# A change to a kernel

A Trainium2 kernel in raw Bass. Each change is traced through the code before it is run; then its result is given, and at the end why.

## The inputs

From the reference program:

~~~python
D_MODEL = 1024
BATCH = 1
SEQ = 1024
DEPTH = 1
DEC_BATCH = 8
DEC_SEQ = 1
PAST_LEN = 2048
PAGE_SIZE = 128
HEAD_DIM = 64
N_HEADS_SB = 8
SB_WIDTH = N_HEADS_SB * HEAD_DIM
SB_BLOCK = 128
SB_BIAS_INIT = -6.0
DIL_CONFIGS = ((128, 1), (512, 4), (2048, 16))
N_DIL_GROUPS = len(DIL_CONFIGS)
HEADS_PER_GROUP = 4
DIL_GROUP_WIDTH = HEADS_PER_GROUP * HEAD_DIM
DIL_WIDTH = N_DIL_GROUPS * DIL_GROUP_WIDTH
IN_SPLITS = (SB_WIDTH,) * 3 + (DIL_WIDTH,) * 3 + (D_MODEL,) * 2
IN_WIDTH = sum(IN_SPLITS)
ROPE_THETA = 10000.0
RMS_EPS = 1e-6
N_EXPERTS = 64
N_EXPERT_GROUPS = 8
TOPK_GROUPS = 4
TOP_K = 8
D_EXPERT = 256
D_SHARED = 256
ROUTED_SCALE = 2.5
MOE_BLOCK_PROMPT = 128
MOE_BLOCK_SAMPLE = 8
kernel_name = 'hybrid_stickbreak_dilated_moe_step'
F32 = jnp.float32
_drawn_inputs = setup_inputs
def setup_inputs(seed: int = 0) -> dict:
    key = jax.random.key(seed)
    ks = iter(jax.random.split(key, 32))
    def nrm(shape, scale=1.0):
        return jax.random.normal(next(ks), shape, jnp.float32) * scale
    def gain(shape):
        return 1.0 + nrm(shape, 0.02)
    n_pages = PAST_LEN // PAGE_SIZE
    n_used = DEC_BATCH * n_pages
    n_pool = n_used + max(1, n_used // 4)
    inp = {}
    inp['x_prompt'] = nrm((BATCH, SEQ, D_MODEL))
    inp['x_sample'] = nrm((DEC_BATCH, DEC_SEQ, D_MODEL))
    inp['cache_sb_kv'] = nrm((DEPTH, n_pool, PAGE_SIZE, 2, N_HEADS_SB, HEAD_DIM))
    inp['page_table'] = jax.random.permutation(next(ks), n_pool)[:n_used].reshape(DEC_BATCH, n_pages).astype(jnp.int32)
    for g, (win, _) in enumerate(DIL_CONFIGS):
        inp['cache_win%d_kv' % g] = nrm((DEPTH, DEC_BATCH, min(win, PAST_LEN), 2, HEADS_PER_GROUP, HEAD_DIM))
    inp['norm1_g'] = gain((DEPTH, D_MODEL))
    inp['w_in'] = nrm((DEPTH, D_MODEL, IN_WIDTH), D_MODEL ** -0.5)
    inp['qn_g'] = gain((DEPTH, HEAD_DIM))
    inp['kn_g'] = gain((DEPTH, HEAD_DIM))
    inp['sb_bias'] = SB_BIAS_INIT + nrm((DEPTH, N_HEADS_SB), 0.1)
    inp['w_br_a'] = nrm((DEPTH, SB_WIDTH, D_MODEL), SB_WIDTH ** -0.5)
    inp['w_br_b'] = nrm((DEPTH, DIL_GROUP_WIDTH, D_MODEL), DIL_GROUP_WIDTH ** -0.5)
    inp['w_out'] = nrm((DEPTH, D_MODEL, D_MODEL), D_MODEL ** -0.5)
    inp['norm2_g'] = gain((DEPTH, D_MODEL))
    inp['w_router'] = nrm((DEPTH, D_MODEL, N_EXPERTS), D_MODEL ** -0.5)
    inp['router_bias'] = nrm((DEPTH, N_EXPERTS), 0.01)
    inp['w_e_gate'] = nrm((DEPTH, N_EXPERTS, D_MODEL, D_EXPERT), D_MODEL ** -0.5)
    inp['w_e_up'] = nrm((DEPTH, N_EXPERTS, D_MODEL, D_EXPERT), D_MODEL ** -0.5)
    inp['w_e_down'] = nrm((DEPTH, N_EXPERTS, D_EXPERT, D_MODEL), D_EXPERT ** -0.5)
    inp['w_s_gate'] = nrm((DEPTH, D_MODEL, D_SHARED), D_MODEL ** -0.5)
    inp['w_s_up'] = nrm((DEPTH, D_MODEL, D_SHARED), D_MODEL ** -0.5)
    inp['w_s_down'] = nrm((DEPTH, D_SHARED, D_MODEL), D_SHARED ** -0.5)
    return inp
def setup_inputs(seed=0):
    import zlib
    import numpy as np
    out = dict(_drawn_inputs(seed))
    spreads = {}
    factors = {'qn_g': 3.554, 'kn_g': 3.178}
    for name, (base, spread) in spreads.items():
        noise = np.random.default_rng([zlib.crc32(name.encode()), seed]).standard_normal(out[name].shape)
        drawn = base * np.exp(spread * noise) if base else spread * noise
        out[name] = __import__('jax').numpy.asarray(drawn.astype(out[name].dtype))
    for name, factor in factors.items():
        out[name] = (out[name] * factor).astype(out[name].dtype)
    return out
~~~

## The kernel

This version passes the check below. Parts that the changes do not touch are left out, as marked.

~~~python
import math
from contextlib import ExitStack
import numpy as np
import concourse.bass as bass
from concourse import mybir
ALU = mybir.AluOpType
ACT = mybir.ActivationFunctionType
F32 = mybir.dt.float32
F32R = mybir.dt.float32r
I32 = mybir.dt.int32
AX_X = mybir.AxisListType.X
P = 128
D = 1024
S = 1024
NS = 8
# ... lines 16 to 20 left out
HD = 64
SBH = 8
SBW = SBH * HD
WIN = (128, 512, 2048)
DIL = (1, 4, 16)
NG = 3
GH = 4
GW = GH * HD
# ... lines 29 to 55 left out
def build(nc, a, o):
# ... lines 57 to 74 left out
    with ExitStack() as ctx:
        sb = lambda name, shape, dt=F32: ctx.enter_context(nc.sbuf_tensor(name, shape, dt))
# ... lines 77 to 81 left out
        ident = sb("ident", [P, P])
# ... lines 83 to 99 left out
def phase_project(nc, a, o, sc, ident, turned):
# ... lines 101 to 103 left out
    NI = len(items)
# ... lines 105 to 118 left out
    with ExitStack() as ctx:
        sb = lambda name, shape, dt=F32: ctx.enter_context(nc.sbuf_tensor(name, shape, dt))
        sem = sc["semaphore"]
# ... lines 122 to 151 left out
        pT = ctx.enter_context(nc.psum_tensor("pT", [P, 2, 512], F32))
# ... lines 153 to 206 left out
        def stores(i):
# ... lines 208 to 212 left out
            if n in (1, 2):
                dst = (sb_prompt[0, 0, r0:r0 + P, n - 1] if t < NT - 1 else sb_sample[0, :, 0, n - 1])
# ... lines 215 to 231 left out
        with nc.Block() as block:
            @block.sync
            def _(sp):
# ... lines 235 to 250 left out
                sp.dma_start(ident[:, :], a["ident"]).then_inc(ident_in, 16)
# ... lines 252 to 254 left out
                sp.dma_start(qkgain[:, 0, :], a["qn_g"].broadcast_to([P, HD])).then_inc(rope_in, 16)
                sp.dma_start(qkgain[:, 1, :], a["kn_g"].broadcast_to([P, HD])).then_inc(rope_in, 16)
# ... lines 257 to 265 left out
                for i in range(NI):
                    t = items[i]["t"]
                    if plan[i]:
# ... lines 269 to 273 left out
                        for dst, c0, w in plan[i]:
                            sp.dma_start(dst, stage[:m, i % NSTAGE, c0:c0 + w]).then_inc(stored[i % NSTAGE], 16)
# ... lines 276 to 311 left out
            def _(act):
# ... lines 313 to 317 left out
                def split_w(u):
# ... lines 319 to 325 left out
                    act.activation(w_hi(u), w_raw(u), ACT.Copy).then_inc(w_hi_ready, 1)
# ... lines 327 to 332 left out
                def take_hT(t):
# ... lines 334 to 338 left out
                    act.activation(rawT(t), pH[:, :].rearrange("p (c t) -> p c t", t=P)[:, :, :m], ACT.Copy).then_inc(raw_ready, 1)
                    act.wait_ge(raw_ready, t + 1)
                    act.activation(hT_hi[:, :, t * P:t * P + m], rawT(t), ACT.Copy).then_inc(hi_ready, 1)
# ... lines 342 to 352 left out
                for i in range(NI + 3):
# ... lines 354 to 365 left out
                    if i < NI:
# ... lines 367 to 376 left out
                        act.activation(stage[:m, i % NSTAGE, :w], pP[:m, i % 4, :w], ACT.Copy, scale=scale).then_inc(stage_ready, 1)
                    j = i - 1
                    if 0 <= j < NI and items[j]["normed"]:
                        m = rows_of(items[j]["t"])
                        act.wait_ge(sqr_used, n_normed[j + 1])
                        act.activation(hrms[:m, :], hss[:m, :], ACT.Sqrt, scale=1.0 / HD, bias=eps[:m, :]).then_inc(hrms_ready, 1)
                    j = i - 3
                    if j >= 0 and items[j]["turned"]:
# ... lines 385 to 390 left out
                        act.activation(turned[:, TURN_BASE[n]:TURN_BASE[n] + 4, t * P:(t + 1) * P],
                                       pT[:, n_turned[j] % 2, :].rearrange("p (c t) -> p c t", t=P),
                                       ACT.Copy).then_inc(turn_copied, 1)
            @block.vector
            def _(dve):
                steps = [0]
                def chain(ins):
                    steps[0] += 1
                    ins.then_inc(dve_step, 1)
                    dve.wait_ge(dve_step, steps[0])
# ... lines 401 to 413 left out
                def norm(i):
# ... lines 415 to 419 left out
                    dve.tensor_reduce(hss[:m, :], sqr[:m, :].rearrange("p (h d) -> p h d", d=HD), AX_X, ALU.add).then_inc(sqr_used, 1)
# ... lines 421 to 441 left out
                def score_keys(n):
# ... lines 443 to 451 left out
                    dve.tensor_reduce(s_z[:, s, c * GP:(c + 1) * GP, :].rearrange("p a h -> p (a h)"),
                                      prod.rearrange("p a (h d) -> p (a h) d", d=HD), AX_X, ALU.add).then_inc(s_score_ready, 1)
# ... lines 454 to 521 left out
def phase_stick(nc, a, o, sc, ident, turned, oT):
    QC = 512
    R = 2
# ... lines 525 to 533 left out
    NI = len(items)
# ... lines 535 to 551 left out
    with ExitStack() as ctx:
        sb = lambda name, shape, dt=F32: ctx.enter_context(nc.sbuf_tensor(name, shape, dt))
        sem = sc["semaphore"]
# ... lines 555 to 558 left out
        before = sb("before", [P, P])
# ... lines 560 to 580 left out
        pO = ctx.enter_context(nc.psum_tensor("pO", [P, QC], F32))
# ... lines 582 to 600 left out
        pv_done = sem("p_pv_done")
# ... lines 602 to 621 left out
        with nc.Block() as block:
# ... lines 623 to 639 left out
            def _(dve):
                dve.wait_ge(consts_in, 64)
                dve.tensor_tensor(own_head[:, :], ident[:, 0:HH], ident[:, 32:32 + HH], ALU.add).then_inc(s_mask_ready, 1)
                for b in (2, 3):
                    dve.wait_ge(s_mask_ready, b - 1)
                    dve.tensor_tensor(own_head[:, :], own_head[:, :], ident[:, 32 * b:32 * b + HH], ALU.add).then_inc(s_mask_ready, 1)
                dve.wait_ge(s_mask_ready, 3)
                for i in range(-1, TICKS):
# ... lines 648 to 667 left out
                    if 0 <= j < NI and items[j]["last"]:
                        it = items[j]
                        dve.wait_ge(pv_done, j + 1)
                        dve.tensor_copy(oT[:, it["hp"], it["c"] * QC:(it["c"] + 1) * QC], pO[:, :]).then_inc(out_copied, 1)
# ... lines 672 to 706 left out
                    if s is not None:
# ... lines 708 to 710 left out
                        dve.tensor_tensor(s_part[:, s % 2, :].rearrange("p (h d) -> p h d", d=HD), s_out.rearrange("p (h d) -> p h d", d=HD),
                                          own_head[:, :].unsqueeze(2).broadcast_to([P, HH, HD]), ALU.mult).then_inc(s_folded, 1)
# ... lines 713 to 715 left out
            def _(pool):
# ... lines 717 to 724 left out
                for i in range(TICKS):
                    if i < NI:
# ... lines 727 to 734 left out
                        dst, old, s_ = later[:, kk], later[:, 1 - kk], soft[:, i % R]
# ... lines 736 to 764 left out
            def _(act):
# ... lines 766 to 768 left out
                act.activation(nones_r[:, :], nones[:, :], ACT.Copy).then_inc(nones_ready, 1)
                for i in range(-1, TICKS):
                    j = i - 2
                    if 0 <= j < NI:
                        off, h = items[j]["off"], 2 * items[j]["hp"]
                        act.wait_ge(sums_ready, j + 1)
                        if j >= R:
                            act.wait_ge(pv_done, j - R + 1)
                        for par in range(2):
                            last = act.activation(prob[:, j % R, par, off:], pZ[:, j % RZ, par, off:], ACT.Exp, bias=bias[:, h + par:h + par + 1])
# ... lines 779 to 798 left out
                    if 0 <= j < NI and not items[j]["last"]:
# ... lines 800 to 803 left out
                        act.activation(later_hi[:, kk, :, off:], later[:, kk, :, off:], ACT.Copy).then_inc(later_hi_ready, 1)
# ... lines 805 to 808 left out
            def _(pe):
# ... lines 810 to 812 left out
                for i in range(-1, TICKS):
                    j = i - 3
                    if 0 <= j < NI:
# ... lines 816 to 825 left out
                        for par in range(2):
                            last = pe.matmul(pO[64 * par:64 * par + 64, off:], v[:, it["kb"], (2 * it["hp"] + par) * HD:(2 * it["hp"] + par + 1) * HD],
                                             prob[:, j % R, par, off:], start=it["first"], stop=it["last"], skip_group_check=True)
                        last.then_inc(pv_done, 1)
                    j = i + 1
                    if j < NI:
# ... lines 832 to 834 left out
                        for par in range(2):
                            b = 64 * par
                            last = pe.matmul(pZ[:, j % RZ, par, it["off"]:], turned[b:b + 64, 4 + it["hp"], it["kb"] * P:(it["kb"] + 1) * P],
# ... lines 838 to 841 left out
                    if 0 <= j < NI:
# ... lines 843 to 847 left out
                        for par in range(2):
                            last = pe.matmul(pZ[:, j % RZ, par, off:], ntri[:, :], soft[:, j % R, par, off:], start=False, stop=True, skip_group_check=True)
                        if not it["first"] and prev < QC:
                            pe.wait_ge(later_lo_ready, n_kept[j])
                            for part in (later_hi, later_lo):
                                for par in range(2):
                                    last = pe.matmul(pZ[:, j % RZ, par, prev:], nones_r[:, :], part[:, 1 - it["kb"] % 2, par, prev:],
# ... lines 855 to 887 left out
def phase_windows(nc, a, o, sc, ident, turned, odT):
# ... lines 889 to 891 left out
    for r in range(STEP[2]):
        items.append(dict(g=2, r=r, b=0, nk=1))
    for part in range(2):
        for r in range(STEP[1]):
            items.append(dict(g=1, r=r, b=part, nk=2 if part else 1))
        for b in range(part * HALF, (part + 1) * HALF):
            items.append(dict(g=0, r=0, b=b, nk=2 if b else 1))
    NI = len(items)
    last_item = [max(i for i, it in enumerate(items) if it["g"] == 0 and it["b"] == t) for t in range(NT - 1)] + [NI]
    PW = GW + 2 * GH
    PR = 8
    ER = 3
    NR = NS * NG * GH
    NU = NS * NG
    caches = (a["cache_win0_kv"], a["cache_win1_kv"], a["cache_win2_kv"])
# ... lines 907 to 914 stand in the diff
        v = ap.rearrange("p (l r) -> p r l", r=STEP[it["g"]])
        return v[:, it["r"], first_block * P:(first_block + blocks) * P]
    def token_rows(ap, it, block):
        v = ap.rearrange("(l r) n -> r l n", r=STEP[it["g"]])
        return v[it["r"], block * P:(block + 1) * P, :]
    def tile_at(i, step):
        return [t for t in range(NT) if last_item[t] + step == i]
    with ExitStack() as ctx:
        sb = lambda name, shape, dt=F32: ctx.enter_context(nc.sbuf_tensor(name, shape, dt))
        sem = sc["semaphore"]
        band = sb("band", [P, 2 * P])
        pairs = sb("pairs", [P, P])
        v = sb("v_win", [P, 3, 2, GW])
# ... lines 928 to 933 stand in the diff
        wg = sb("wg", [P, 2, NG, GH])
        wd = sb("wd", [P, NG, GH])
        den = sb("den", [P, GH])
        part = sb("part", [P, NG, GW])
        mixed = sb("mixed", [P, 2, GW])
# ... lines 939 to 941 left out
        vals = sb("v_cache", [P, NS, NG, GW])
        new = sb("new_rows", [NS, 3 * DW])
        prod = sb("prod_win", [P, 2, GW])
        prodn = sb("prod_new", [NS, DW])
        z = sb("z_win", [P, NR])
        znew = sb("z_new", [NS, NG * GH])
        zt = sb("z_turned", [NR, P + 1])
        mde = sb("mde", [NR, 3])
        smax = sb("smax", [NR, 1])
        mden = sb("mden", [NS, NG * GH, 3])
        em = sb("em", [P, NS, NG * GH, NS])
        vnew = sb("v_new_part", [NS, NG, GW])
        s_packed = sb("packed_win", [NS, NG, GW + 2 * GH])
        pS = ctx.enter_context(nc.psum_tensor("pS_d", [P, 2, GH // 2, 2 * P], F32))
        pT = ctx.enter_context(nc.psum_tensor("pT_d", [P, GH * 2 * P], F32))
        pO = ctx.enter_context(nc.psum_tensor("pO_d", [P, 2, 512], F32))
        pM = ctx.enter_context(nc.psum_tensor("pM_d", [P, 512], F32))
        pX = ctx.enter_context(nc.psum_tensor("pX_win", [P, 512], F32))
        consts_in = sem("d_consts_in")
        v_in = [sem(f"d_v_in{i}") for i in range(3)]
        packed_out = [sem(f"d_packed_out{i}") for i in range(PR)]
        comb_in = [sem(f"d_comb_in{i}") for i in range(2)]
        s_ready = sem("d_s_ready")
        s_masked = sem("d_s_masked")
        step = sem("d_step")
        nmax_ready = sem("d_nmax_ready")
        e_ready = sem("d_e_ready")
# ... lines 969 to 974 stand in the diff
        share_ready = sem("d_share_ready")
        part_step = sem("d_part_step")
        mixed_ready = sem("d_mixed_ready")
        mixed_psum = sem("d_mixed_psum")
# ... lines 979 to 987 left out
        zt_psum = sem("w_zt_psum")
# ... lines 989 to 993 left out
        e_psum = sem("w_e_psum")
        em_zero = sem("w_em_zero")
        em_ready = sem("w_em_ready")
# ... lines 997 to 999 left out
        v_value = [16 * sum(items[j]["nk"] for j in range(i % 3, i + 1, 3)) for i in range(NI)]
        out_value = [16 * (i // PR + 1) for i in range(NI)]
        with nc.Block() as block:
            @block.sync
            def _(sp):
                def load_sample(s):
                    if s >= 2:
                        sp.wait_ge(z_ready, NG * (s - 1))
                    sp.dma_start(q[:, s % 2, :], sc["samp"][s:s + 1, Q0:Q0 + DW].broadcast_to([P, DW])).then_inc(kq_in[s % 2], 16)
                    for g in range(NG):
                        rows = caches[g][0, s].rearrange("(p r) a h d -> p r (a h d)", r=DIL[g])[:, 0, :]
                        sp.dma_start(keys[:, s % 2, g * GW:(g + 1) * GW], rows[:, :GW]).then_inc(kq_in[s % 2], 16)
                sp.dma_start(pairs[:, :], a["pairs"]).then_inc(consts_in, 16)
# ... lines 1013 to 1019 stand in the diff
                        if i >= 3:
                            sp.wait_ge(pv_done, i - 2)
                        for k in range(it["nk"]):
                            rows = token_rows(sc["dv"][:, g * GW:(g + 1) * GW], it, it["b"] - it["nk"] + 1 + k)
                            sp.dma_start(v[:, i % 3, k, :], rows).then_inc(v_in[i % 3], 16)
                    if i == 0:
                        load_sample(1)
                    if i == ZNEW:
                        sp.wait_ge(znew_ready, 1)
# ... lines 1029 to 1035 stand in the diff
                        sp.dma_start(token_rows(sc["od"][it["g"], :S, :], it, it["b"]), packed[:, j % PR, :]).then_inc(packed_out[j % PR], 16)
                    if i >= 3 and i % 2 == 1 and 2 + (i - 3) // 2 < NS:
                        load_sample(2 + (i - 3) // 2)
                    if i == VNEW - 2:
                        sp.wait_ge(mde_ready, 1)
# ... lines 1041 to 1044 left out
                for g in range(NG):
                    sp.dma_start(sc["od"][g, S:T, :], s_packed[:, g, :]).then_inc(s_packed_out, 16)
                sp.wait_ge(s_packed_out, 16 * NG)
            @block.tensor
            def _(pe):
                def sample_values(groups):
                    for g in groups:
                        for h in range(GH):
                            for s in range(NS):
                                dst = pX[:NS, g * GW:(g + 1) * GW] if g < 2 else pO[:NS, (NI - 2) % 2, :GW]
                                last = pe.matmul(dst[:, h * HD:(h + 1) * HD],
                                                 em[:, s, g * GH + h, :], vals[:, s, g, h * HD:(h + 1) * HD],
                                                 start=(s == 0), stop=(s == NS - 1))
                    last.then_inc(spv_done, 1)
                for i in range(-1, STEPS):
                    if i + 1 < NI:
                        it = items[i + 1]
                        g, nk = it["g"], it["nk"]
                        if i >= 0:
                            pe.wait_ge(s_masked, i + 1)
                        for h in range(GH):
                            b = 64 * (h % 2)
                            qt = tokens(turned[b:b + 64, 8 + 2 * g + h // 2, :], it, it["b"], 1)
                            kt = tokens(turned[b:b + 64, 14 + 2 * g + h // 2, :], it, it["b"] - nk + 1, nk)
                            last = pe.matmul(pS[:, h % 2, h // 2, :nk * P], qt, kt, start=True, stop=True)
                        last.then_inc(s_ready, 1)
                    j = i - 1
                    if 0 <= j < NI:
                        nk = items[j]["nk"]
                        pe.wait_ge(e_ready, j + 1)
                        if j >= 1:
                            pe.wait_ge(eT_ready, j)
                        for h in range(GH):
                            for k in range(nk):
                                last = pe.transpose(pT[:, (h * nk + k) * P:(h * nk + k + 1) * P], e[:, j % ER, h, k * P:(k + 1) * P], ident[:, :])
                        last.then_inc(eT_psum, 1)
                    j = i - 2
                    if 0 <= j < NI:
                        nk = items[j]["nk"]
# ... lines 1084 to 1095 stand in the diff
                    if i == ZM:
                        pe.wait_ge(se_ready, 1)
                        pe.transpose(pX[:, :NR], zt[:, :P], ident[:NR, :NR]).then_inc(e_psum, 1)
                    if i == SPV:
                        pe.wait_ge(em_ready, 1)
                        pe.wait_ge(vals_in, 16 * NU)
                        pe.wait_ge(packed_ready, NI - 1)
                        sample_values((0, 1, 2))
                    for t in tile_at(i, TURN_M):
                        m = rows_of(t)
                        pe.wait_ge(mixed_ready, t + 1)
                        if t:
                            pe.wait_ge(odT_ready, t)
                        for c in range(2):
                            last = pe.transpose(pM[:, c * P:c * P + m], mixed[:m, t % 2, c * P:(c + 1) * P], ident[:m, :m])
                        last.then_inc(mixed_psum, 1)
            @block.scalar
            def _(act):
                for i in range(STEPS):
                    if i < NI:
                        nk = items[i]["nk"]
                        act.wait_ge(nmax_ready, i + 1)
                        if i >= PR:
                            act.wait_ge(packed_out[i % PR], out_value[i - PR])
                        for h in range(GH):
                            last = act.activation(e[:, i % ER, h, :nk * P], e[:, i % ER, h, :nk * P], ACT.Exp, bias=nmax[:, i % ER, h:h + 1],
                                                  accum_out=packed[:, i % PR, GW + GH + h:GW + GH + h + 1])
                        last.then_inc(e_ready, 1)
                    j = i - 1
                    if 0 <= j < NI:
                        nk = items[j]["nk"]
                        act.wait_ge(eT_psum, j + 1)
# ... lines 1128 to 1133 stand in the diff
                    for t in tile_at(i, WEIGH):
                        m = rows_of(t)
                        act.wait_ge(wg_sub, t + 1)
                        act.activation(wg[:m, t % 2, :, :], wg[:m, t % 2, :, :], ACT.Exp).then_inc(wg_ready, 1)
                    for t in tile_at(i, TURN_M):
                        m = rows_of(t)
                        act.wait_ge(mixed_psum, t + 1)
                        act.activation(odT[:, :, t * P:t * P + m], pM[:, :2 * P].rearrange("p (c t) -> p c t", c=2)[:, :, :m],
                                       ACT.Copy).then_inc(odT_ready, 1)
            @block.vector
            def _(dve):
                steps = [0]
                def chain(ins):
                    steps[0] += 1
                    ins.then_inc(step, 1)
                    dve.wait_ge(step, steps[0])
                def score(u):
                    s, g = divmod(u, NG)
                    if g == 0:
                        dve.wait_ge(kq_in[s % 2], 64 * (s // 2 + 1))
                    dve.tensor_tensor(prod[:, u % 2, :], keys[:, s % 2, g * GW:(g + 1) * GW], q[:, s % 2, g * GW:(g + 1) * GW], ALU.mult).then_inc(prod_ready, 1)
                    dve.wait_ge(prod_ready, u + 1)
                    c = u * GH
                    dve.tensor_reduce(z[:, c:c + GH], prod[:, u % 2, :].rearrange("p (h d) -> p h d", d=HD), AX_X, ALU.add).then_inc(z_ready, 1)
                dve.wait_ge(consts_in, 32)
                for i in range(STEPS):
                    if i < NI:
                        it = items[i]
                        nk = it["nk"]
                        if it["g"] == 2:
                            mask = pairs[:, :]
                        else:
                            mask = band[:, (2 - nk) * P:]
# ... lines 1167 to 1169 left out
                        ev = e[:, i % ER, :, :nk * P]
                        dve.tensor_tensor(e[:, i % ER, :, :nk * P].rearrange("p (a b) n -> p b a n", b=2), pS[:, :, :, :nk * P],
                                          mask.unsqueeze(1).unsqueeze(1).broadcast_to([P, 2, GH // 2, nk * P]), ALU.add).then_inc(s_masked, 1)
                        dve.wait_ge(s_masked, i + 1)
                        if i >= PR:
# ... lines 1175 to 1183 stand in the diff
                        chain(dve.tensor_tensor(prodn[:, :], new[:, :DW], new[:, DW:2 * DW], ALU.mult))
                        dve.tensor_reduce(znew[:, :], prodn[:, :].rearrange("p (n d) -> p n d", d=HD), AX_X, ALU.add).then_inc(znew_ready, 1)
                    for u in units_at(i):
                        score(u)
                    if i == ZT:
                        dve.wait_ge(zt_psum, 1)
                        chain(dve.tensor_copy(zt[:, :P], pX[:NR, :P]))
                        dve.wait_ge(znew_back, 16)
                        chain(dve.tensor_reduce(mde[:, 0:1], zt[:, :], AX_X, ALU.max))
                        dve.tensor_scalar(smax[:, :], mde[:, 0:1], -1.0, None, ALU.mult).then_inc(smax_ready, 1)
                    if i == ZM:
                        dve.wait_ge(se_ready, 1)
                        dve.tensor_copy(mde[:, 2:3], zt[:, P:P + 1]).then_inc(mde_ready, 1)
                    if i == EM:
                        dve.wait_ge(e_psum, 1)
                        dve.wait_ge(em_zero, 1)
                        for s in range(NS):
                            last = dve.tensor_copy(em[:, s, :, s], pX[:, s * 12:(s + 1) * 12])
                        last.then_inc(em_ready, 1)
                    if i == VNEW:
                        dve.wait_ge(mde_back, 16)
                        w3 = mden[:, :, 2:3].broadcast_to([NS, NG * GH, HD])
                        chain(dve.tensor_tensor(vnew[:, :, :].rearrange("p g (h d) -> p (g h) d", d=HD),
                                                new[:, 2 * DW:].rearrange("p (n d) -> p n d", d=HD), w3, ALU.mult))
                    if i == PACK:
                        dve.wait_ge(spv_done, 1)
                        dve.tensor_tensor(s_packed[:, 0:2, :GW], pX[:NS, :].rearrange("p (g n) -> p g n", g=2), vnew[:, 0:2, :], ALU.add)
                        dve.tensor_tensor(s_packed[:, 2, :GW], pO[:NS, (NI - 2) % 2, :GW], vnew[:, 2, :], ALU.add)
                        for k in range(2):
                            last = dve.tensor_copy(s_packed[:, :, GW + k * GH:GW + (k + 1) * GH],
                                                   mden[:, :, k].rearrange("p (g h) -> p g h", h=GH))
                        last.then_inc(s_packed_ready, 1)
                    for t in tile_at(i, MIX):
                        m = rows_of(t)
                        w = wg[:m, t % 2, :, :]
                        dve.wait_ge(wg_ready, t + 1)
                        chain(dve.tensor_tensor(wd[:m, :, :], w, comb[:m, t % 2, :, GW + GH:], ALU.mult))
# ... lines 1221 to 1223 left out
                        dve.tensor_tensor(w, w, den[:m, :].unsqueeze(1).broadcast_to([m, NG, GH]), ALU.mult).then_inc(share_ready, 1)
                        if t >= POOL_MIXED:
                            dve.wait_ge(share_ready, t + 1)
                            dve.wait_ge(mixed_ready, t)
                            for g in range(NG):
                                last = dve.tensor_tensor(part[:m, g, :].rearrange("p (h d) -> p h d", d=HD),
                                                         comb[:m, t % 2, g, :GW].rearrange("p (h d) -> p h d", d=HD),
                                                         wg[:m, t % 2, g, :].unsqueeze(2).broadcast_to([m, GH, HD]), ALU.mult)
# ... lines 1232 to 1235 left out
                    for t in tile_at(i, WEIGH):
# ... lines 1237 to 1239 left out
                        chain(dve.tensor_tensor(top[:m, :], cb[:, 0, GW:GW + GH], cb[:, 1, GW:GW + GH], ALU.max))
                        chain(dve.tensor_tensor(top[:m, :], top[:m, :], cb[:, 2, GW:GW + GH], ALU.max))
                        if t >= 2:
                            dve.wait_ge(mixed_ready, t - 1)
                        dve.tensor_tensor(wg[:m, t % 2, :, :], cb[:, :, GW:GW + GH], top[:m, :].unsqueeze(1).broadcast_to([m, NG, GH]), ALU.subtract).then_inc(wg_sub, 1)
            @block.gpsimd
            def _(pool):
                pool.memset(em[:, :, :, :], 0.0).then_inc(em_zero, 1)
                def load_parts(t):
                    m = rows_of(t)
                    if t < NT - 1:
                        for k in range(PR):
                            done = [i for i in range(last_item[t] + 1) if i % PR == k]
                            pool.wait_ge(packed_out[k], out_value[done[-1]])
                    else:
                        pool.wait_ge(s_packed_out, 16 * NG)
                    pool.dma_start(comb[:m, t % 2, :, :], sc["od"][:, t * P:t * P + m, :].rearrange("g t n -> t g n")).then_inc(comb_in[t % 2], 16)
                def mix(t):
# ... lines 1258 to 1261 left out
                    for g in range(NG):
                        pool.tensor_tensor(part[:m, g, :].rearrange("p (h d) -> p h d", d=HD), comb[:m, t % 2, g, :GW].rearrange("p (h d) -> p h d", d=HD),
                                           wg[:m, t % 2, g, :].unsqueeze(2).broadcast_to([m, GH, HD]), ALU.mult).then_inc(part_step, 1)
# ... lines 1265 to 1270 left out
                for s in range(NS):
                    pool.wait_ge(packed_ready, s + 1)
                    for g in range(NG):
                        rows = caches[g][0, s].rearrange("(p r) a h d -> p r (a h d)", r=DIL[g])[:, 0, :]
                        pool.dma_start(vals[:, s, g, :], rows[:, GW:]).then_inc(vals_in, 16)
# ... lines 1276 to 1283 left out
def phase_gate(nc, a, o, sc, turned, oT, odT):
# ... lines 1285 to 1290 left out
    NI = KC * 3
# ... lines 1292 to 1294 left out
    with ExitStack() as ctx:
        sb = lambda name, shape, dt=F32: ctx.enter_context(nc.sbuf_tensor(name, shape, dt))
        sem = sc["semaphore"]
# ... lines 1298 to 1303 left out
        A1, B1 = SBW // P * D, SBW // P * D + GW // P * D
# ... lines 1305 to 1308 left out
        pG = ctx.enter_context(nc.psum_tensor("pG", [P, 2, 4, 512], F32))
# ... lines 1310 to 1322 left out
        with nc.Block() as block:
# ... lines 1324 to 1375 left out
            def _(act):
                def split(m):
# ... lines 1378 to 1380 left out
                    act.activation(w_hi[:, m % RW], w_raw[:, m % RW], ACT.Copy).then_inc(w_hi_ready, 1)
                def split_h(piece):
                    n, c0, c1 = PIECES[piece]
                    act.wait_ge(h_in[piece], 16)
                    act.activation(hT_hi[:, c0:c1, n * NC:(n + 1) * NC], h_raw[:, n, c0:c1, :], ACT.Copy).then_inc(h_hi_ready, 1)
                def move_windows(s):
                    for g in range(NG):
                        src = caches[g][0, s].rearrange("w a h d -> (w a h d)")[2 * GW:]
                        dst = win_s[g][0, s].rearrange("w a h d -> (w a h d)")[:(WIN[g] - 1) * 2 * GW]
                        act.dma_start(dst.rearrange("(p n) -> p n", p=P), src.rearrange("(p n) -> p n", p=P)).then_inc(copies_out, 16)
# ... lines 1391 to 1409 left out
                act.wait_ge(copies_out, 16 * NG * NS)
# ... lines 1411 to 1443 left out
def phase_out_route(nc, a, o, sc, ident, turned, expert_row, slot_info):
# ... lines 1445 to 1475 left out
    with ExitStack() as ctx:
        sb = lambda name, shape, dt=F32: ctx.enter_context(nc.sbuf_tensor(name, shape, dt))
        sem = sc["semaphore"]
# ... lines 1479 to 1496 left out
        before = sb("before_r", [P, P])
        ones = sb("ones_r", [P, P])
        earlier = sb("earlier", [P, EG, EG])
# ... lines 1500 to 1533 left out
        pT = ctx.enter_context(nc.psum_tensor("pT2", [P, D], F32))
        pR = ctx.enter_context(nc.psum_tensor("pR", [P, 512], F32))
# ... lines 1536 to 1586 left out
        with nc.Block() as block:
            @block.sync
            def _(sp):
# ... lines 1590 to 1592 left out
                for dst, src in ((before[:, :], a["before"]), (ones[:, :], a["ones"]), (earlier[:, :, :], a["earlier"]),
                                 (number[:, :], a["number"]), (tokid[:, :], a["tokid"]), (turn_first[:, :], a["turn_first"]),
                                 (rbias[:, :], a["router_bias"].broadcast_to([P, E]))):
                    sp.dma_start(dst, src).then_inc(consts_in, 16)
# ... lines 1597 to 1656 left out
            def _(pe):
# ... lines 1658 to 1728 left out
                pe.matmul(pR[0:1, :NBLK], eb[:NBLK, 1:2], ident[:NBLK, :NBLK], start=True, stop=True).then_inc(eb_psum, 1)
# ... lines 1730 to 1734 left out
                pe.transpose(pT[:, 3 * P:3 * P + NBLK], tail_weight, ident[:NBLK, :NBLK]).then_inc(table_psum, 1)
# ... lines 1736 to 1747 left out
            def _(act):
                def high_mix(t):
# ... lines 1750 to 1752 left out
                    act.activation(mix_hi[:, t % 2, :, :m], mixT[:, :, t * P:t * P + m], ACT.Copy).then_inc(mhi_ready, 1)
                high_mix(0)
                for c in range(KC):
                    act.wait_ge(w_in[c], 16)
                    act.activation(wo_hi[:, c, :], wo[:, c, :], ACT.Copy).then_inc(whi_ready, 1)
                high_mix(1)
                act.wait_ge(set_up, 2)
                for b in range(NT + 2):
# ... lines 1761 to 1775 left out
                    if 0 <= u < NT:
                        m = rows_of(u)
                        act.wait_ge(h2T_psum, u + 1)
                        act.activation(h2T[:, :, u * P:u * P + m], pT[:, :].rearrange("p (c t) -> p c t", t=P)[:, :, :m], ACT.Copy).then_inc(h2T_ready, 1)
                    u = b - 2
                    if 0 <= u < NT:
# ... lines 1782 to 1785 left out
                        act.activation(scores[:m, u % 2, :], pR[:m, :E], ACT.Sigmoid).then_inc(scores_ready, 1)
                act.wait_ge(mlo_ready, NT)
                for i in range(NGU):
# ... lines 1789 to 1792 left out
                    act.activation(up[:, i % 2, :], pG[:, i % 2, 1, :NC], ACT.Copy).then_inc(silu_ready, 1)
            @block.vector
            def _(dve):
                steps = [0]
                def chain(ins):
                    steps[0] += 1
                    ins.then_inc(step, 1)
                    dve.wait_ge(step, steps[0])
# ... lines 1801 to 1925 left out
                dve.tensor_copy(expert_row[0:1, :NBLK], pR[0:1, :NBLK]).then_inc(row_ready, 1)
                hidden(NGU - 1)
                dve.wait_ge(table_psum, 1)
                dve.tensor_copy(slot_info[:, :, 0], pT[:, :NBLK]).then_inc(slots_ready, 1)
                dve.tensor_copy(slot_info[:, :, 1], pT[:, P:P + NBLK]).then_inc(slots_ready, 1)
                dve.tensor_copy(slot_info[:, :, 2].bitcast(F32), pT[:, 2 * P:2 * P + NBLK]).then_inc(slots_ready, 1)
                dve.tensor_copy(slot_info[:, :, 3].bitcast(F32), pT[:, 3 * P:3 * P + NBLK]).then_inc(slots_ready, 1)
# ... lines 1933 to 1941 left out
def phase_experts(nc, a, o, sc, ident, expert_row, slot_info):
# ... lines 1943 to 1952 left out
    with ExitStack() as ctx:
        sb = lambda name, shape, dt=F32: ctx.enter_context(nc.sbuf_tensor(name, shape, dt))
        sem = sc["semaphore"]
# ... lines 1956 to 1978 left out
        pX = ctx.enter_context(nc.psum_tensor("pX", [P, 2, 512], F32))
# ... lines 1980 to 2014 left out
        with nc.Block() as block:
# ... lines 2016 to 2182 left out
            def _(act):
                def gu_high(it, j, k):
# ... lines 2185 to 2188 left out
                    act.activation(ghi[:, r, k, :, :].rearrange("p c f -> p (c f)"), w[:, r, k, :], ACT.Copy).then_inc(ghi_ready, 1)
                def rows_high(it, j, q):
# ... lines 2191 to 2194 left out
                    act.activation(xhi[:, r, 4 * q:4 * q + 4, :], pX[:, q, :].rearrange("p (c t) -> p c t", t=P), ACT.Copy).then_inc(xhi_ready, 1)
                def w_high(it, j):
# ... lines 2197 to 2200 left out
                    act.activation(whi[:, r, :], w[:, r, 2, :], ACT.Copy).then_inc(whi_ready, 1)
# ... lines 2202 to 2206 left out
                def hid_high(it, j):
# ... lines 2208 to 2211 left out
                    act.activation(hhi[:, r, :, :], hT, ACT.Copy).then_inc(hhi_ready, 1)
# ... lines 2213 to 2215 left out
                def put(it, j):
# ... lines 2217 to 2220 left out
                    act.activation(y[:, :], pY[:, :], ACT.Copy, scale=scale[:, j % 2, 2:3]).then_inc(y_copied, 1)
                    act.activation(y_tail[:, :], pQ[:, :QW], ACT.Copy, scale=scale[:, j % 2, 3:4]).then_inc(y_copied, 1)
# ... lines 2223 to 2246 left out
            def _(dve):
# ... lines 2248 to 2263 left out
                def take_tail(it, j):
# ... lines 2265 to 2268 left out
                    dve.tensor_copy(xt[:, r, :, :].rearrange("p (q c) t -> p q c t", c=JC),
                                    pX[:, 0, :JC * P].rearrange("p (c q t) -> p q c t", c=JC, q=QT)).then_inc(xt_ready, 1)
# ... lines 2271 to 2315 left out
    sem = sc["semaphore"]
# ... lines 2317 to 2370 left out
~~~

## The check

Each version is built for the chip and then run in the instruction-level simulator with its race detector on. The run must end, and the outputs must be finite and agree with the reference within bounds. A version can fail by a data race, a semaphore race, a deadlock, NaN or inf, wrong values, a read of memory that it has not written, or a refusal by the build. The simulator fills memory that was never written with NaN and refuses most reads of bytes that still belong to an earlier tile.

## Change 1, to the kernel above

~~~diff
--- before.py
+++ after.py
@@ -907,8 +907,8 @@
     Q0, K0, V0 = 3 * SBW, 3 * SBW + DW, 3 * SBW + 2 * DW
     units_at = lambda i: [u for u in range(NU) if 1 + u * 2 // 3 == i]
     ZNEW, ZT, ZE, ZM, EM, VNEW = 2, 18, 19, 20, 21, 23
-    SPV, PACK = NI + 1, NI + 5
-    WEIGH, MIX, TURN_M = 6, 7, 9
+    SPV, PACK = NI + 2, NI + 6
+    WEIGH, MIX, TURN_M = 7, 8, 10
     POOL_MIXED = HALF
     STEPS = NI + TURN_M + 3
     def tokens(ap, it, first_block, blocks):
@@ -928,6 +928,7 @@
         e = sb("e_win", [P, ER, GH, 2 * P])
         nmax = sb("nmax2", [P, ER, GH])
         eT = sb("eT", [P, 2, GH * 2 * P])
+        flat_o = sb("out_turned", [P, 2, GW])
         packed = sb("packed", [P, PR, PW])
         comb = sb("comb", [P, 2, NG, PW])
         top = sb("top", [P, GH])
@@ -969,6 +970,8 @@
         eT_psum = sem("d_eT_psum")
         eT_ready = sem("d_eT_ready")
         pv_done = sem("d_pv_done")
+        flat_o_ready = sem("d_out_turned_ready")
+        o_psum = sem("d_o_psum")
         packed_ready = sem("d_packed_ready")
         wg_sub = sem("d_wg_sub")
         wg_ready = sem("d_wg_ready")
@@ -1013,7 +1016,7 @@
                 sp.dma_start(band[:, :], a["band"]).then_inc(consts_in, 16)
                 sp.dma_start(new[:, :], sc["samp"][:, Q0:]).then_inc(new_in, 16)
                 load_sample(0)
-                for i in range(NI + 3):
+                for i in range(NI + 4):
                     if i < NI:
                         it = items[i]
                         g = it["g"]
@@ -1029,7 +1032,7 @@
                         sp.dma_start(sc["znew"], znew[:, :]).then_inc(znew_out, 16)
                         sp.wait_ge(znew_out, 16)
                         sp.dma_start(zt[:, P:P + 1], sc["znew"].rearrange("s (n a) -> (s n) a", a=1)).then_inc(znew_back, 16)
-                    j = i - 3
+                    j = i - 4
                     if j >= 0:
                         it = items[j]
                         sp.wait_ge(packed_ready, j + 1)
@@ -1084,12 +1087,23 @@
                         pe.wait_ge(eT_ready, j + 1)
                         pe.wait_ge(v_in[j % 3], v_value[j])
                         if j >= 2:
+                            pe.wait_ge(flat_o_ready, j - 1)
+                        for pair in range(GH // 2):
+                            for k in range(nk):
+                                for par in range(2):
+                                    h = 2 * pair + par
+                                    last = pe.matmul(pO[64 * par:64 * par + 64, j % 2, GW + pair * P:GW + (pair + 1) * P],
+                                                     v[:, j % 3, k, h * HD:(h + 1) * HD],
+                                                     eT[:, j % 2, (h * nk + k) * P:(h * nk + k + 1) * P], start=(k == 0), stop=(k == nk - 1))
+                        last.then_inc(pv_done, 1)
+                    j = i - 3
+                    if 0 <= j < NI:
+                        pe.wait_ge(flat_o_ready, j + 1)
+                        if j >= 2:
                             pe.wait_ge(packed_ready, j - 1)
-                        for h in range(GH):
-                            for k in range(nk):
-                                last = pe.matmul(pO[:, j % 2, h * HD:(h + 1) * HD], eT[:, j % 2, (h * nk + k) * P:(h * nk + k + 1) * P],
-                                                 v[:, j % 3, k, h * HD:(h + 1) * HD], start=(k == 0), stop=(k == nk - 1))
-                        last.then_inc(pv_done, 1)
+                        for pair in range(GH // 2):
+                            last = pe.transpose(pO[:, j % 2, pair * P:(pair + 1) * P], flat_o[:, j % 2, pair * P:(pair + 1) * P], ident[:, :])
+                        last.then_inc(o_psum, 1)
                     if i == ZT - 1:
                         pe.wait_ge(z_ready, NU)
                         pe.transpose(pX[:NR, :P], z[:, :], ident[:, :]).then_inc(zt_psum, 1)
@@ -1128,6 +1142,12 @@
                         if j >= 2:
                             act.wait_ge(pv_done, j - 1)
                         act.activation(eT[:, j % 2, :GH * nk * P], pT[:, :GH * nk * P], ACT.Copy).then_inc(eT_ready, 1)
+                    j = i - 2
+                    if 0 <= j < NI:
+                        act.wait_ge(pv_done, j + 1)
+                        if j >= 2:
+                            act.wait_ge(o_psum, j - 1)
+                        act.activation(flat_o[:, j % 2, :], pO[:, j % 2, GW:2 * GW], ACT.Copy).then_inc(flat_o_ready, 1)
                     if i == ZE:
                         act.wait_ge(smax_ready, 1)
                         act.activation(zt[:, :], zt[:, :], ACT.Exp, bias=smax[:, :], accum_out=mde[:, 1:2]).then_inc(se_ready, 1)
@@ -1175,9 +1195,9 @@
                             dve.wait_ge(packed_out[i % PR], out_value[i - PR])
                         chain(dve.tensor_reduce(packed[:, i % PR, GW:GW + GH], ev, AX_X, ALU.max))
                         dve.tensor_scalar(nmax[:, i % ER, :], packed[:, i % PR, GW:GW + GH], -1.0, None, ALU.mult).then_inc(nmax_ready, 1)
-                    j = i - 3
+                    j = i - 4
                     if 0 <= j < NI:
-                        dve.wait_ge(pv_done, j + 1)
+                        dve.wait_ge(o_psum, j + 1)
                         dve.tensor_copy(packed[:, j % PR, :GW], pO[:, j % 2, :GW]).then_inc(packed_ready, 1)
                     if i == 0:
                         dve.wait_ge(new_in, 16)
~~~

### Trace

1. The diff, hunk by hunk.
- Constants: `SPV, PACK` become NI+2, NI+6; `WEIGH, MIX, TURN_M` become 7, 8, 10; `STEPS` grows by one.
- New SBUF tensor `flat_o` [P, 2, GW].
- New semaphores `flat_o_ready`, `o_psum`.
- SP loop runs `NI + 4` trips.
- SP stores `packed` at `j = i - 4`.
- PE: the value matmuls swap operands and write `pO[64*par:64*par+64, j % 2, GW + pair*P : ...]`; a new block at `j = i - 3` transposes `flat_o` into `pO[:, j % 2, :GW]`. The wait on `packed_ready` moves from the matmul block to the transpose block; the matmul block waits on `flat_o_ready` instead.
- ACT: new copy of `pO[:, j % 2, GW:2*GW]` into `flat_o`.
- DVE: the copy into `packed` moves to `j = i - 4` and waits on `o_psum`.

2. Counts. The printed loop `b in range(part * HALF, ...)` covers the 8 prompt blocks, so HALF = 4. For g=1, two blocks of 128 per residue give STEP[1] = 4. For g=2, one block of 128 per residue gives STEP[2] = 8. NI = 8 + 2·(4+4) = 24, STEPS = 37. The definitions of STEP and HALF are left out. SP's last trip i = 27 gives j = 23, in range.

3. Shapes and values. The matmul has lhsT `v[:, j % 3, k, h*HD:(h+1)*HD]` [128 keys, 64] and rhs `eT` [128 keys, 128 queries], giving [64, 128] on partitions 0 or 64, a 32-aligned start. Columns run from 256 to 511, inside the 512-column slot. The transpose of `flat_o` columns pair·128.. yields [query, 64·par + d] at columns pair·128 + 64·par + d = h·64 + d, the layout `packed` expects. ACT reads PSUM and writes SBUF in fp32; all operands are legal. `flat_o` slot j%2 is written whole by ACT before PE's `wait_ge(flat_o_ready, j + 1)`.

4. Written-bits. The Trainium skill, "PSUM — Partial Sum Buffer", states that a starting matmul clears the bits of the bank only on the quadrants it writes. With nk = 2 the order is (k0,par0), (k0,par1), (k1,par0), (k1,par1). par0 covers quadrants 0–1 and par1 quadrants 2–3, so neither start clears the other group. Pair 0 ends before pair 1 starts. The transposes into a bank never fall inside an open group of that bank. Whether the interleaved groups pass without `skip_group_check` is not shown by printed lines.

5. Banks. `pO` is [P, 2, 512] fp32, so each slot is 512·4 = 2 KiB, one bank. Slot j%2 now has four users: the matmuls of item j (columns 256–511), the ACT copy (reads 256–511), the transposes (write 0–255), and the DVE copy (reads 0–255). The same page warns that two engines on one bank and quadrant collide even on disjoint columns, so each pair needs an order.
- Matmuls j → ACT copy j: `act.wait_ge(pv_done, j + 1)`.
- ACT copy j → transposes j: `pe.wait_ge(flat_o_ready, j + 1)`.
- Transposes j → DVE copy j: `dve.wait_ge(o_psum, j + 1)`.
- DVE copy j → transposes j+2: `pe.wait_ge(packed_ready, j - 1)`, which for item j+2 is the value j+1.
- ACT copy j → matmuls j+2: `flat_o_ready >= j + 1`.
- DVE copy j against matmuls j+2: is anything left, now that the `packed_ready` wait has moved?

6. First trips, j = 0, slot 0. PE at i = 3 issues the matmuls of item 1, then transposes item 0 after `flat_o_ready >= 1`, and `o_psum` reaches 1. PE at i = 4 issues scores for item 5 after `s_masked >= 5`, the e transposes of item 3 after `e_ready >= 4` and `eT_ready >= 3`, then the matmuls of item 2 into slot 0 after `eT_ready >= 3`, `v_in[2]` and `flat_o_ready >= 1`.
DVE at i = 4 runs: mask add (`s_masked` = 5), max, nmax, then `wait_ge(o_psum, 1)` and the copy of `pO[:, 0, :GW]`.
Does any PE wait imply that copy? `s_masked >= 5` is raised earlier in the same DVE trip, before the copy. `e_ready >= 4` comes from ACT at i = 3, which needs `nmax_ready >= 4` from DVE trip 3. `eT_ready >= 3` and `flat_o_ready >= 1` come from ACT trips 3 and 2. `v_in[2]` comes from SP trip 2, before any `packed_ready` wait. None implies `packed_ready >= 1`. The reverse order fails too: DVE's `o_psum >= 1` is met at PE trip 3, before the matmuls of item 2. Both sides are released by nearly the same event, the mask add of item 4, and the matmuls cover all four quadrants of the bank that DVE reads. The pair is unordered.

7. The ACT copy of item 2 (ACT trip 4) reads the same bank after `pv_done >= 3` and `o_psum >= 1`; its trip starts with `nmax_ready >= 5`, also raised before DVE's copy of item 0. That page counts read against read as a collision, so this is a second unordered pair.

8. Middle trip, j = 10, PE i = 14. The matmuls of item 12 wait on `s_masked >= 15`, `eT_ready >= 13`, `flat_o_ready >= 11`, `v_in[0]`. SP loads item 12 at trip 12, after `packed_ready >= 8` from trip 11. The ACT wait on `packed_out` at trip 13 implies only item 5. The DVE copy of item 10 needs `packed_ready >= 11` to be covered. The gap repeats on every trip.

9. `flat_o` reuse. ACT writes slot j%2 after `o_psum >= j - 1`, the transposes of item j−2 that read it. Closed by that wait. The `eT` and `v` reuse waits on `pv_done` keep their meaning.

10. Deadlock. PE trip i needs `packed_ready >= i - 4`, from DVE trip i−1, which needs `o_psum` from PE trip i−2. ACT trip i needs `pv_done >= i - 1` from PE trip i, whose matmuls need only ACT trip i−1. PE's transposes at trip i need ACT trip i−1. ACT trip 8 needs the store of item 0, from DVE trip 4. Every wait points backwards in these lines.

11. Last trips. `sample_values` runs at i = 26 after `packed_ready >= 23`, writing `pO[:NS, 0, :GW]`; item 22's DVE copy at trip 26 gives 23, and ACT's copy of item 22 precedes it through `flat_o_ready` and `o_psum`. PE trip 26 transposes item 23 into slot 1 first. DVE's copy needs `o_psum >= 23` from PE trip 25, so no cycle forms. PACK = 30 and the final tile at 24+10 = 34 lie below 37. The lines that call `load_parts` and `mix` are left out.

12. Weighing. Values, shapes and semaphore counts hold, and no cycle appears. The fault found is the missing order between DVE's read of `pO[:, j % 2, :GW]` and the matmuls of item j+2 in the same bank, first at PE trip 4 and on every trip after. The bytes are disjoint, but the two engines share the bank and its quadrants, so it would show as a PSUM bank conflict. No printed line shows a refusal over interleaved groups. The forecast is a data race.

Verdict before the run: it fails with a data race (chance of passing: 25 in 100).

### Result

The version failed with a data race.

~~~text
PsumBankConflict: PSUM bank conflict (core 0): DVE READ(pO_d) and the earlier PE WRITE(pO_d) both use PSUM bank 4, partitions 0-31, and nothing orders them: the earlier instruction is PE instruction #2013 and engine DVE is only synchronized with PE instructions through #2002.
Prior Instruction I-6188 :  PE Matmult out=[dt.float32@pO_d_set+384:[[1024, 64], [1, 128]]] in=[dt.float32@eT_set+256:[[2048, 128], [1, 128]], dt.float32@v_win_set+1152:[[1536, 128], [1, 64]]] start_tensor_calc=True stop_tensor_calc=True tile_size=(128, 64) tile_position=(0, 0) 
Current Instruction I-7237 : DVE TensorCopy wait:S[d_o_psum]>=1 out=[dt.float32@packed_set:[[2112, 128], [1, 256]]] in=[dt.float32@pO_d_set:[[1024, 128], [1, 256]]]  update:S[d_packed_ready]++1
~~~

## Trying a fix

Step 6 found this pair. The PE write is item 2's matmul, pair 1, par 0, at `pO` column 384; the DVE read is item 0's, released by `d_o_psum` >= 1. The matmul block needs a wait on `packed_ready`, which also closes step 7's pair through `pv_done`.

~~~diff
--- before.py
+++ after.py
@@ -1089,4 +1089,5 @@
                         if j >= 2:
                             pe.wait_ge(flat_o_ready, j - 1)
+                            pe.wait_ge(packed_ready, j - 1)
                         for pair in range(GH // 2):
                             for k in range(nk):
~~~

Item j's matmuls now follow the copy of item j - 2 into `packed`, and ACT's read follows those matmuls. At PE trip i the wait needs DVE trip i, whose `o_psum` comes from PE trip i - 1 and whose scores come from that trip too, so no cycle forms. No count or space changes. The remaining risk is a fault hidden until later: the interleaved groups first run with nk = 2 at item 13, though they lie in different quadrants. Chance of passing: 85 in 100.

The patched version passed the check.

The run confirms that the one added wait orders the reported pair and that the nk = 2 groups pass; it was not run on a chip. The patch cures the fault. It gives up any overlap of item j's matmuls with the copy of item j - 2. `pe.wait_ge(packed_ready, j - 1)` before the transposes is now redundant. The forecast's item 13 rests on step 2's inference, since `STEP` and `HALF` are left out.

## Why change 1 failed

The rule is in the Trainium skill, "PSUM — Partial Sum Buffer": two engines on one bank and quadrant collide even on disjoint columns. In the kernel before the change, `pe.wait_ge(packed_ready, j - 1)` stood before the value matmuls and protected the bank; the change moved it to the transposes. A chip would be harmed when the two accesses overlap in time, with status 1004 and wrong reads (not run).

The trace in hindsight. Step 6 decided it: it named item 2's matmuls against DVE's copy of item 0.

One false phrase, in step 10: "whose matmuls need only ACT trip i−1". They also wait on `v_in[j % 3]` and queue behind `s_masked >= i + 1` from DVE trip i.

Step 2's NI = 24 was inferred, with `STEP` and `HALF` left out; step 11 rests on it.

Step 4's doubt is settled: the interleaved groups, which the patched version keeps, passed the check. Step 7's second pair, ACT's read against DVE's read, is not in the message, which reports one pair; in the patched version ACT's read follows the matmuls, which follow the DVE copy.

To carry over. When a change adds a pipeline stage that reuses other columns of a PSUM bank, or moves a wait from one PE block to another, list every engine that touches that bank and find the wait for each pair across slot reuse. Disjoint columns in one bank and quadrant give two engines no protection.
